# A change to a kernel

A Trainium2 kernel in raw Bass. Each change is traced through the code before it is run; then its result is given, and at the end why.

## The inputs

From the reference program:

~~~python
D_MODEL = 1024
BATCH = 1
SEQ = 1024
DEPTH = 1
DEC_BATCH = 8
DEC_SEQ = 4
PAST_LEN = 8192
PAGE_SIZE = 128
SSM_D_INNER = 1536
SSM_HEAD_DIM = 64
SSM_HEADS = SSM_D_INNER // SSM_HEAD_DIM
SSM_GROUPS = 4
SSM_HEADS_PER_GROUP = SSM_HEADS // SSM_GROUPS
SSM_STATE = 128
SSM_CONV = 4
SSM_CHUNK = 128
SSM_CONV_DIM = SSM_D_INNER + 2 * SSM_GROUPS * SSM_STATE
GM_WIDTH = 512
GM_GROUPS = 4
GM_GROUP_DIM = GM_WIDTH // GM_GROUPS
GM_CHUNK = 128
IN_DIM = SSM_D_INNER + SSM_CONV_DIM + SSM_HEADS + 2 * GM_WIDTH
MEM_LEN = 256
MEM_HEADS = 4
MEM_HEAD_DIM = D_MODEL // MEM_HEADS
MOE_GROUPS = 4
MOE_EXPERTS_PER_GROUP = 4
MOE_EXPERTS = MOE_GROUPS * MOE_EXPERTS_PER_GROUP
MOE_TOP_K = 2
MOE_D_FF = 512
MOE_BLOCK = 128
NORM_EPS = 1e-6
kernel_name = 'hybrid_ssd_gmlp_hmoe_decode_step'
~~~

The reference program's inputs, by name, type and shape:

~~~text
x_prompt: float32 [1, 1024, 1024]
x_sample: float32 [8, 4, 1024]
mem_prompt: float32 [1, 256, 1024]
state_ssm: float32 [1, 8, 24, 64, 128]
state_conv: float32 [1, 8, 3, 2560]
cache_mem_k: float32 [1, 8, 256, 4, 256]
cache_mem_v: float32 [1, 8, 256, 4, 256]
norm_mix: float32 [1, 1024]
w_in: float32 [1, 1024, 5144]
conv_w: float32 [1, 4, 2560]
conv_b: float32 [1, 2560]
dt_bias: float32 [1, 24]
a_log: float32 [1, 24]
d_skip: float32 [1, 24]
ssm_norm: float32 [1, 1536]
w_a_proj: float32 [1, 1536, 1024]
gm_ln_g: float32 [1, 512]
gm_ln_b: float32 [1, 512]
gm_ws: float32 [1, 4, 128, 128]
gm_bs: float32 [1, 4, 128]
w_b_proj: float32 [1, 512, 1024]
w_gate: float32 [1, 1024, 2048]
b_gate: float32 [1, 2048]
w_out: float32 [1, 1024, 1024]
norm_mem: float32 [1, 1024]
norm_memkv: float32 [1, 1024]
w_mem_q: float32 [1, 1024, 1024]
w_mem_k: float32 [1, 1024, 1024]
w_mem_v: float32 [1, 1024, 1024]
w_mem_o: float32 [1, 1024, 1024]
norm_ffn: float32 [1, 1024]
w_router_group: float32 [1, 1024, 4]
b_router_group: float32 [1, 4]
w_router_expert: float32 [1, 1024, 16]
b_router_expert: float32 [1, 4, 4]
w_expert_gate: float32 [1, 16, 1024, 512]
w_expert_up: float32 [1, 16, 1024, 512]
w_expert_down: float32 [1, 16, 512, 1024]
norm_final: float32 [1024]
~~~

## The kernel

This version passes the check below. Parts that the changes do not touch are left out, as marked.

~~~python
from contextlib import ExitStack
import numpy as np
import concourse.bass as bass
import concourse.mybir as mybir
from concourse.alu_op_type import AluOpType as ALU
ACT = mybir.ActivationFunctionType
AX = mybir.AxisListType.X
F32 = mybir.dt.float32
I32 = mybir.dt.int32
U32 = mybir.dt.uint32
F32R = mybir.dt.float32r
P = 128
BANK = 512
D = 1024
SEQ = 1024
NB, LS = 8, 4
NS = NB * LS
T = SEQ + NS
NC = SEQ // P
NT = NC + 1
TP = NT * P
DK = D // P
# ... lines 23 to 47 left out
    def __init__(self, eng, sem, base=0):
        self.eng, self.sem, self.base, self.n = eng, sem, base, 0
# ... lines 50 to 77 left out
    def sem(self, name):
        s = self.nc.alloc_semaphore(name)
        self.sems.append(s)
        return s
# ... lines 82 to 92 left out
    ps = g.psum
# ... lines 94 to 123 left out
def stage_norm(g, tag, x, gain, dst, tiles, x_dram=None):
    nc, ps = g.nc, g.psum
    RING = 3
# ... lines 127 to 192 left out
def matmul3(nc, out, ah, al, w_h, w_l, start, stop):
    nc.tensor.matmul(out, ah, w_h, start=start, stop=False)
    nc.tensor.matmul(out, ah, w_l, start=False, stop=False)
    return nc.tensor.matmul(out, al, w_h, start=False, stop=stop)
class TurnedIn:
    def __init__(self, g, at):
        self.w = g.alias32("t_w", [P, 2, DK, P], at)
        self.s_w = [g.sem(f"t_w_loaded{i}") for i in range(2)]
        self.w_in = g.d["w_in"][0].rearrange("(k p) n -> p k n", p=P)
    def load(self, sp, q, col):
        sp.dma_start(self.w[:, q], self.w_in[:, :, col]).then_inc(self.s_w[q], 16)
class RowsIn:
    RING = 3
# ... lines 206 to 217 left out
        self.sample = vec[:, 2 * P + H:2 * P + H + DK * NS].rearrange("p (k t) -> p k t", t=NS)
# ... lines 219 to 247 left out
def stage_rows(g, first):
    nc, ps = g.nc, g.psum
    hh, hl = g.hT_high, g.hT_low
    x, gr, w, w_in = first.x, first.gain, first.w, first.w_in
    RING = first.RING
    NZ = DI // BANK
    TA, TB = 6, 3
    with ExitStack() as ctx:
        wh = g.sb("r_w_high", [P, DK, BANK], F32R, ctx=ctx)
# ... lines 257 to 270 left out
        ah, al = g.acs_parts
# ... lines 272 to 274 left out
        s_w = [g.sem(f"r_w_loaded{i}") for i in range(2)]
        s_wdt = g.sem("r_wdt_loaded")
        s_spare = g.sem("r_spare_rows_zeroed")
        s_mm = g.sem("r_product")
# ... lines 279 to 295 left out
        PW, VB = 4, 5
        QC = P // NS
        sample = first.sample
# ... lines 299 to 310 left out
        def _(sp):
# ... lines 312 to 314 left out
            sp.dma_start(w[:, 1], w_in[:, :, first_col[1]:first_col[1] + BANK]).then_inc(s_w[1], 16)
# ... lines 316 to 323 left out
            for scr in (g.res_scr, g.h_scr):
                sp.dma_start(scr[TP:T + P, :], x[NS:2 * NS, NC % RING, :]).then_inc(s_spare, 16)
            for j in range(2, NZ + 1):
                sp.wait_ge(s_wl, PW * (j - 1))
                sp.wait_ge(s_mm, (j - 1) * NT)
                sp.dma_start(w[:, j % 2], w_in[:, :, first_col[j]:first_col[j] + BANK]).then_inc(s_w[j % 2], 16)
            sp.wait_ge(s_wl, PW * NZ)
            sp.wait_ge(s_mm, NZ * NT)
# ... lines 332 to 336 left out
            for i in range(2):
                sp.dma_start(g.acs_scr[2 * i], ah[:, i, :].bitcast(F32)).then_inc(s_ast, 16)
                sp.dma_start(g.acs_scr[2 * i + 1], al[:, i, :].bitcast(F32)).then_inc(s_ast, 16)
# ... lines 340 to 342 left out
        def _(pe):
            def turn(t):
                pe.wait_ge(s_xn, t + 1)
                if t >= 2:
                    pe.wait_ge(s_hl, t - 1)
                b = TB if t % 2 else TA
                for k in range(DK):
                    tr = nc.tensor.transpose(ps[:, b + k // 4, (k % 4) * P:(k % 4 + 1) * P],
                                             x[:, t % RING, k * P:(k + 1) * P], g.ident[:])
                tr.then_inc(s_tr, 1)
# ... lines 353 to 362 left out
            def sample_product(j, n):
                if j == 0:
                    pe.wait_ge(s_hr, 1)
                pe.wait_ge(s_ev, n - 2)
                for k in range(DK):
                    for i in range(QC):
                        mm = nc.tensor.matmul(ps[i * NS:(i + 1) * NS, n % 3, 0:P], sample[:, k, :],
                                              w[:, j % 2, k, i * P:(i + 1) * P], start=(k == 0), stop=(k == DK - 1))
                mm.then_inc(s_mm, 1)
            def product(j, c):
                n = j * NT + c
                if j == 0:
                    pe.wait_ge(s_hl, c + 1)
                if n >= 3:
                    pe.wait_ge(s_ev, n - 2)
                for k in range(DK):
                    if c == 0 and k % 2 == 0:
                        pe.wait_ge(s_wl, PW * j + k // 2 + 1)
                    if n == 0 and k == DK // 2:
                        turn(1)
                    mm = matmul3(nc, ps[:, n % 3, :], tile(hh, c)[:, k, :], tile(hl, c)[:, k, :], wh[:, k, :],
                                 wl[:, k, :], k == 0, k == DK - 1)
                    if c == NC - 1 and k % 2 and k < DK - 1:
                        mm.then_inc(s_wf, 1)
                mm.then_inc(s_mm, 1)
# ... lines 388 to 432 left out
        def _(act):
# ... lines 434 to 449 left out
            def sums_high():
# ... lines 451 to 453 left out
                nc.scalar.activation(ah[:, 0, :], src, ACT.Copy).then_inc(s_ahr, 1)
                act.wait_ge(s_alr, 1)
                nc.scalar.activation(ah[:, 1, :], ah[:, 0, :].bitcast(F32), ACT.Copy, scale=-1.0)
                nc.scalar.activation(al[:, 1, :], al[:, 0, :].bitcast(F32), ACT.Copy, scale=-1.0).then_inc(s_ahr, 1)
            def w_high(j):
                if j:
                    act.wait_ge(s_w[j % 2], 16 * ((j + 1) // 2))
                for p in range(PW):
                    if j and p < PW - 1:
                        act.wait_ge(s_wf, (j - 1) * (PW - 1) + p + 1)
                    elif j:
                        act.wait_ge(s_mm, j * NT - 1)
                    nc.scalar.activation(piece(wh, p), raw(j, p), ACT.Copy).then_inc(s_wh, 1)
            def w_high_first(p):
                act.wait_ge(first.s_w0[p], 16)
                nc.scalar.activation(piece(wh, p), raw(0, p), ACT.Copy).then_inc(s_wh, 1)
# ... lines 470 to 490 left out
            for j in range(NZ + 1):
                for c in range(NT):
# ... lines 493 to 497 left out
                    act.wait_ge(s_mm, n + 1)
# ... lines 499 to 510 left out
                    elif j:
                        m = n - NT
                        if m == 2:
                            act.wait_ge(s_vs, 16 * QC)
# ... lines 515 to 518 left out
                        act.dma_start(g.z_scr[c, :, (j - 1) * BANK:j * BANK], zs[:, m % 3, :]).then_inc(s_zst[m % 3], 16)
# ... lines 520 to 534 left out
        def _(dve):
            nc.vector.memset(g.acs[:, NC, :], 0.0)
            nc.vector.memset(dtT[:, T:TP], 0.0).then_inc(s_dte, 1)
# ... lines 538 to 547 left out
            def w_low_piece(j, p):
                dve.wait_ge(s_wh, j * PW + p + 1)
# ... lines 550 to 566 left out
            for c in range(2, NT):
                if c + 1 < NT:
                    normed(c + 1)
                if c == NC:
                    dve.wait_ge(s_hh, NT)
                    nc.vector.tensor_copy(sample, turned(c)[:, :, 0:NS]).then_inc(s_hr, 1)
# ... lines 573 to 609 left out
            nc.vector.tensor_tensor(al[:, 0, :], ps[0:H, 6:8, :].rearrange("p b t -> p (b t)"),
                                    ah[:, 0, :].bitcast(F32), ALU.subtract).then_inc(s_alr, 1)
            dve.wait_ge(s_ev, NT)
            def rows(c):
                return P if c < NC else NS
            for c in range(NT):
                n = rows(c)
                if c == NC:
                    dve.wait_ge(s_vs, 16 * QC)
# ... lines 619 to 647 left out
def stage_turned(g, first):
    nc, ps = g.nc, g.psum
    hh, hl = g.hT_high, g.hT_low
    WT, GB = 6, 7
    with ExitStack() as ctx:
        w, s_w = first.w, first.s_w
        wh = g.sb("t_w_high", [P, 2, DK, P], F32R, ctx=ctx)
# ... lines 655 to 663 left out
        s_mm = g.sem("t_product")
# ... lines 665 to 704 left out
        def _(pe):
            def tile(f):
# ... lines 707 to 714 left out
                mm.then_inc(s_mm, 1)
# ... lines 716 to 757 left out
        def _(act):
            act.sem_inc(s_pf, 2)
            def high(f, n, q):
                act.wait_ge(s_w[q], n * 16)
                nc.scalar.activation(wh[:, q], w[:, q], ACT.Copy).then_inc(s_wh, 1)
# ... lines 763 to 765 left out
            with act.Fori(0, CF // 2) as i:
                for q in range(2):
                    act.wait_ge(s_mm, i * 2 + q + 1)
# ... lines 769 to 785 left out
            for f in range(GMF):
                act.wait_ge(s_mm, CF + f + 1)
# ... lines 788 to 795 left out
        def _(dve):
# ... lines 797 to 802 left out
            def low(f, q):
                dve.wait_ge(s_wh, f + 1)
                nc.vector.tensor_tensor(wl[:, q], w[:, q], wh[:, q].bitcast(F32), ALU.subtract).then_inc(s_wl, 1)
# ... lines 806 to 865 left out
def stage_ssd(g):
    nc, ps = g.nc, g.psum
# ... lines 868 to 876 left out
    with ExitStack() as ctx:
# ... lines 878 to 895 left out
        w = g.sb("s_w", [P, 2, DK, P], ctx=ctx)
        wh = g.sb("s_w_high", [P, 2, DK, P], F32R, ctx=ctx)
# ... lines 898 to 912 left out
        s_w = [g.sem(f"s_w_loaded{i}") for i in range(2)]
# ... lines 914 to 935 left out
        def _(sp):
# ... lines 937 to 952 left out
            def load_w(i, q):
                sp.dma_start(w[:, q], w_gate[:, :, bass.ds(i * P, P)]).then_inc(s_w[q], 16)
# ... lines 955 to 992 left out
        def _(pe):
# ... lines 994 to 1013 left out
            def turn(c, gg):
                n, q = c * 4 + gg, gg % 2
                pe.wait_ge(s_yn, n + G + 1)
                pe.wait_ge(s_ye, n + 4)
                pe.wait_ge(s_xr, min(n + 5, STEPS) if isinstance(c, int) else n + 5)
                for j in range(3):
                    tr = nc.tensor.transpose(ps[:, TR, j * P:(j + 1) * P], yn[:, q, j * P:(j + 1) * P], g.ident[:])
                tr.then_inc(s_yt, 1)
# ... lines 1022 to 1066 left out
        def _(act):
# ... lines 1068 to 1072 left out
            def high(i, q, n):
                act.wait_ge(s_w[q], n * 16)
                nc.scalar.activation(wh[:, q], w[:, q], ACT.Copy).then_inc(s_wh, 1)
            def rows(c, gg):
                n, q = c * 4 + gg, gg % 2
                act.wait_ge(s_tx, n + 1)
                act.wait_ge(s_st, n + 1)
                nc.scalar.copy(xrb[:, q, :], ps[:, TR, :]).then_inc(s_xr, 1)
# ... lines 1081 to 1143 left out
        def _(dve):
# ... lines 1145 to 1147 left out
            def low(i, q):
                dve.wait_ge(s_wh, i + 1)
                nc.vector.tensor_tensor(wl[:, q], w[:, q], wh[:, q].bitcast(F32), ALU.subtract).then_inc(s_wl, 1)
# ... lines 1151 to 1236 left out
def stage_ssd_sample(g, merge):
    nc, ps, c = g.nc, g.psum, NC
    XW = R * HD
    gain = VEC["ssm_norm"]
    RING, OUTS, PT = 5, 3, 3
# ... lines 1242 to 1246 left out
    with ExitStack() as ctx:
# ... lines 1248 to 1319 left out
        def _(pe):
            own = g.ident[0:NS, 0:NS]
            for gg in range(G):
                rows = slice(gg * NS, (gg + 1) * NS)
# ... lines 1324 to 1351 left out
            def turn(u):
                pe.wait_ge(s_h0[u % RING], 16 * (u // RING + 1))
                if u < 2:
                    pe.wait_ge(s_xd, 1)
                    pe.wait_ge(s_xt, 1)
                    pe.wait_ge(s_bs, 1)
                else:
                    pe.wait_ge(s_hc, u - 1)
                for b in range(NB):
                    tr = nc.tensor.transpose(ps[:, TB[u % 2] + b // 4, (b % 4) * P:(b % 4 + 1) * P], h0[:, u % RING, b, :],
                                             g.ident[:])
                tr.then_inc(s_ht, 1)
# ... lines 1364 to 1433 left out
        def _(dve):
# ... lines 1435 to 1490 left out
            nc.vector.tensor_tensor(g.yT[:, :, SEQ:T].rearrange("p (g k) t -> p k g t", k=PT),
# ... lines 1492 to 1494 left out
class MergeIn:
    KT = XF + GMF
    KS = (slice(XF, KT), slice(0, XF))
    def __init__(self, g, at):
        self.g, self.at = g, at
        self.w = g.alias32("m_w", [P, self.KT, P], at)
        self.s_w = [g.sem(f"m_w_loaded{i}") for i in range(2)]
# ... lines 1502 to 1504 left out
    def load(self, sp, f, q):
        sp.dma_start(self.w[:, self.KS[q]], self.src[q][:, :, bass.ds(f * P, P)]).then_inc(self.s_w[q], 16)
def stage_merge(g, first, query_w):
    nc, ps, d = g.nc, g.psum, g.d
    yh, yl = g.y_parts
    uh, ul = g.u_parts
    KT, KS = first.KT, first.KS
    with ExitStack() as ctx:
        g.sb("m_w_place", [P, KT, P], ctx=ctx)
        w = first.w
        wh = g.sb("m_w_high", [P, KT, P], F32R, ctx=ctx)
        wl = g.sb("m_w_low", [P, KT, P], F32R, ctx=ctx)
        gt = g.sb("m_gates", [P, 2, T], ctx=ctx)
        mo = g.sb("m_out", [P, 2, T], ctx=ctx)
        s_w, s_yb, s_ho = first.s_w, first.s_yb, first.s_ho
# ... lines 1520 to 1523 left out
        s_mm = g.sem("m_product")
        s_pr = g.sem("m_gated")
        s_ad = g.sem("m_added")
# ... lines 1527 to 1531 left out
        def _(sp):
# ... lines 1533 to 1541 left out
            sp.wait_ge(s_ad, 1)
            gates(1)
            query_w(sp, s_qw)
            with sp.Fori(1, DK // 2) as i:
                for s in range(2):
# ... lines 1547 to 1549 left out
                    sp.wait_ge(s_ad, f)
# ... lines 1551 to 1557 left out
        def _(pe):
            def product(m, q, acts):
                ah, al = ((uh, ul), (yh, yl))[q]
                pe.wait_ge(s_wl, m + 3)
                pe.wait_ge(s_pr, m + 1)
                kt = XF if q else GMF
                for n in range(3):
                    x = slice(n * SLAB, (n + 1) * SLAB)
                    for k in range(kt):
                        if n == 0:
                            acts(k)
                        j = (0 if q else XF) + k
                        mm = matmul3(nc, ps[:, 3 * q + n, 0:SLAB], wh[:, j, :], wl[:, j, :], ah[:, k, x], al[:, k, x],
                                     k == 0, k == kt - 1)
                mm.then_inc(s_mm, 1)
            product(0, 0, lambda k: pe.wait_ge(s_sl, k + 1))
            product(1, 1, lambda k: pe.wait_ge(s_sl, GMF + k + 1))
            with pe.Fori(1, DK) as f:
                product(f * 2, 0, lambda k: None)
                product(f * 2 + 1, 1, lambda k: None)
        @block.scalar
        def _(act):
            def w_high(f, q):
                act.wait_ge(s_w[q], f * 16 + 16)
                act.wait_ge(s_mm, f * 2 + q + 1)
                nc.scalar.activation(wh[:, KS[q]], w[:, KS[q]], ACT.Copy, scale=0.5).then_inc(s_wh, 1)
            act.sem_inc(s_mm, 2)
# ... lines 1585 to 1594 left out
            def tile(i, s, more):
# ... lines 1596 to 1599 left out
                act.wait_ge(s_ad, f + 1)
                act.dma_start(g.merged_scr[f], mo[:, s, :]).then_inc(s_st[s], 16)
# ... lines 1602 to 1607 left out
        def _(dve):
            def w_low(f, q):
                dve.wait_ge(s_wh, f * 2 + q + 1)
                nc.vector.scalar_tensor_tensor(wl[:, KS[q]], w[:, KS[q]], 0.5, wh[:, KS[q]].bitcast(F32),
                                               ALU.mult, ALU.subtract).then_inc(s_wl, 1)
            def gated(f, q):
                dve.wait_ge(s_mm, f * 2 + q + 3)
# ... lines 1615 to 1634 left out
        def _(pool):
            with pool.Fori(0, DK // 2) as i:
                for s in range(2):
# ... lines 1638 to 1640 left out
                    nc.gpsimd.tensor_tensor(mo[:, s, :], gt[:, 0, :], gt[:, 1, :], ALU.add).then_inc(s_ad, 1)
def stage_out_query(g, x, x_dram, w, qT, qT_at, kv_at):
    nc, ps, d = g.nc, g.psum, g.d
    wv = d["w_out"][0].rearrange("(k p) n -> p k n", p=P)
# ... lines 1645 to 1650 stand in the diff
        act_T, al = g.R1T, g.R1_low
        ah = g.sb("v_act_high", [P, DK, T], F32R, ctx=ctx)
# ... lines 1653 to 1656 left out
        uh = g.sb("v_q_w_high", [P, 2, DK, P], F32R, ctx=ctx)
        ul = g.sb("v_q_w_low", [P, 2, DK, P], F32R, ctx=ctx)
# ... lines 1659 to 1664 stand in the diff
        s_sq, s_ms, s_rs, s_xn, s_tr, s_hh, s_hl = (g.sem("v_" + n) for n in (
            "squared", "mean", "rstd", "normed", "turned", "h_high", "h_low"))
        s_uh, s_ul, s_um, s_pf = (g.sem("v_q_" + n) for n in ("w_high", "w_low", "product", "read"))
        block = ctx.enter_context(nc.Block("out_query"))
        def cols(c):
# ... lines 1670 to 1675 stand in the diff
            return slice(n * SLAB, (n + 1) * SLAB)
        def turned(c):
            return ps[:, TB:TB + 2, :].rearrange("p b (k t) -> p (b k) t", t=P)[:, :, 0:rows(c)]
        @block.sync
        def _(sp):
# ... lines 1681 to 1688 stand in the diff
                if i:
                    sp.wait_ge(s_z, 1)
# ... lines 1691 to 1696 stand in the diff
                for q in range(2):
                    sp.wait_ge(s_ul, i * 2 + q + 1)
                    sp.dma_start(uw[:, q], wq[:, :, bass.ds(i * 2 * P + q * P, P)]).then_inc(s_uw[q], 16)
        @block.gpsimd
        def _(pool):
            nc.gpsimd.memset(x[:, NT - 1, :], 0.0).then_inc(s_z, 1)
            nc.gpsimd.memset(act_T[:, :, T:TP], 0.0).then_inc(s_az, 1)
            for c in range(NT):
                pool.wait_ge(s_sq, c + 1)
                nc.gpsimd.tensor_scalar(ss[:, c:c + 1], ss[:, c:c + 1], 1.0 / D, EPS, ALU.mult, ALU.add).then_inc(s_ms, 1)
                pool.wait_ge(s_ms, c + 1)
# ... lines 1708 to 1715 stand in the diff
                    pe.wait_ge(s_ad, n - MB + 1)
# ... lines 1717 to 1725 stand in the diff
                pe.wait_ge(s_xn, c + 1)
                pe.wait_ge(s_hl, c)
                for k in range(DK):
                    tr = nc.tensor.transpose(ps[:, TB + k // 4, (k % 4) * P:(k % 4 + 1) * P],
                                             xn[:, c % 2, k * P:(k + 1) * P], g.ident[:])
                tr.then_inc(s_tr, 1)
            def query(f, q, first):
                pe.wait_ge(s_ul, f + 3)
                pe.wait_ge(s_pf, f + 1)
                for n in range(3):
                    if first:
                        pe.wait_ge(s_ad, 2 * NT - 1 + min(n, 1))
                        if n == 1:
                            turn(NT - 1)
                        pe.wait_ge(s_hl, 3 * n + 3)
                    for k in range(DK):
# ... lines 1742 to 1751 stand in the diff
            query(0, 0, True)
            query(1, 1, False)
            with pe.Fori(1, DK // 2) as i:
                for q in range(2):
                    query(i * 2 + q, q, False)
        @block.scalar
        def _(act):
            act.sem_inc(s_pf, 2)
            def w_high(j, p):
                if j:
                    act.wait_ge(s_w[j][p], 16)
                if j and p < PW - 1:
                    act.wait_ge(s_wf, p + 1)
                elif j:
                    act.wait_ge(s_mm, NT)
                nc.scalar.activation(piece(wh, p), piece(w, p), ACT.Copy).then_inc(s_wh, 1)
            def high(c):
                if c % TPP == 0:
                    act.wait_ge(s_a[c // TPP], 16)
                nc.scalar.activation(ah[:, :, cols(c)], act_T[:, :, cols(c)], ACT.Copy).then_inc(s_ah, 1)
            def square(c):
                act.wait_ge(s_ad, NT + c + 1)
                if c >= 2:
                    act.wait_ge(s_tr, c - 1)
                nc.scalar.activation(xn[:, c % 2, :], x[:, c, :], ACT.Square, accum_out=ss[:, c:c + 1]).then_inc(s_sq, 1)
            def h_high(c):
                act.wait_ge(s_tr, c + 1)
                nc.scalar.activation(ah[:, :, cols(c)], turned(c), ACT.Copy).then_inc(s_hh, 1)
# ... lines 1780 to 1782 left out
            def write(i, q):
                act.wait_ge(s_um, i * 2 + q + 1)
                nc.scalar.activation(qT[:, i * 2 + q, 0:T].rearrange("p (n t) -> p n t", t=SLAB),
                                     ps[:, 3 * q:3 * q + 3, 0:SLAB], ACT.Copy).then_inc(s_pf, 1)
            w_high(0, 0)
# ... lines 1788 to 1794 stand in the diff
            for q in range(2):
                q_high(0, q)
# ... lines 1797 to 1809 left out
        def _(dve):
            dve.sem_inc(s_ul, 2)
            def w_low(j, p):
                dve.wait_ge(s_wh, j * PW + p + 1)
                nc.vector.tensor_tensor(piece(wl, p), piece(w, p), piece(wh, p).bitcast(F32),
                                        ALU.subtract).then_inc(s_wl, 1)
            def low(c):
# ... lines 1817 to 1827 stand in the diff
                                               ALU.mult, ALU.mult).then_inc(s_xn, 1)
            def h_low(c):
                dve.wait_ge(s_hh, c + 1)
                nc.vector.tensor_tensor(al[:, :, cols(c)], turned(c), ah[:, :, cols(c)].bitcast(F32),
# ... lines 1832 to 1834 left out
                nc.vector.tensor_tensor(ul[:, q], uw[:, q], uh[:, q].bitcast(F32), ALU.subtract).then_inc(s_ul, 1)
            w_low(0, 0)
# ... lines 1837 to 1856 stand in the diff
            for c in range(NT - 2, NT):
                h_low(c)
# ... lines 1859 to 1861 left out
def stage_memory(g, kT, vr):
    nc, ps, d = g.nc, g.psum, g.d
    wkv = [d[n][0].rearrange("(k p) n -> p k n", p=P) for n in ("w_mem_k", "w_mem_v")]
    KT, PB, RING, PW = 0, 4, 4, 4
    with ExitStack() as ctx:
        w = g.sb("k_w", [P, RING, 2, BANK], ctx=ctx)
        wh = g.sb("k_w_high", [P, 2, DK, BANK], F32R, ctx=ctx)
        wl = g.sb("k_w_low", [P, 2, DK, BANK], F32R, ctx=ctx)
# ... lines 1870 to 1873 left out
        s_w = [g.sem(f"k_w_loaded{i}") for i in range(RING)]
# ... lines 1875 to 1877 left out
        s_wh, s_wl, s_mm, s_ev, s_tr, s_ka = (g.sem("k_" + x) for x in (
            "w_high", "w_low", "product", "read", "turned", "kT_lower"))
# ... lines 1880 to 1887 left out
        def _(sp):
            def load_w(i):
                j, p = i // PW, i % PW
                if i >= RING:
                    sp.wait_ge(s_wl, i - RING + 1)
                src = wkv[j // 2][:, 2 * p:2 * p + 2, (j % 2) * BANK:(j % 2 + 1) * BANK]
                sp.dma_start(w[:, i % RING], src).then_inc(s_w[i % RING], 16)
# ... lines 1895 to 1897 left out
            for i in range(4 * PW):
# ... lines 1899 to 1913 left out
        def _(pe):
# ... lines 1915 to 1920 left out
            def product(n):
                j, t = n // MT, n % MT
                pe.wait_ge(s_ml, min(n + 1, MT))
                if n >= 4:
                    pe.wait_ge(s_ev, n - 3)
                for k in range(DK):
                    if t == 0 and k % 2 == 0:
                        pe.wait_ge(s_wl, PW * j + k // 2 + 1)
                    mm = matmul3(nc, ps[:, PB + n % 4, :], mh[:, k, t * P:(t + 1) * P], ml_[:, k, t * P:(t + 1) * P],
                                 wh[:, j % 2, k, :], wl[:, j % 2, k, :], k == 0, k == DK - 1)
                mm.then_inc(s_mm, 1)
            for t in range(MT):
                turn_mem(t)
            for n in range(6):
                product(n)
# ... lines 1936 to 1941 left out
            for n in range(6, 8):
                product(n)
        @block.scalar
        def _(act):
            def w_high(j, p):
                i = j * PW + p
                act.wait_ge(s_w[i % RING], 16 * (i // RING + 1))
                if j >= 2:
                    act.wait_ge(s_mm, MT * (j - 1))
                nc.scalar.activation(part(wh, j, p), raw(i), ACT.Copy).then_inc(s_wh, 1)
            def read(n):
                j, t = n // MT, n % MT
                act.wait_ge(s_mm, n + 1)
                dst = (krp, vr)[j // 2][:, t, (j % 2) * BANK:(j % 2 + 1) * BANK]
# ... lines 1956 to 1965 left out
            for p in range(PW):
                w_high(1, p)
            for n in range(8):
                read(n)
                if n in (1, 3):
                    for p in range(PW):
# ... lines 1972 to 1977 left out
        def _(dve):
            def w_low(j, p):
                i = j * PW + p
                dve.wait_ge(s_wh, i + 1)
                nc.vector.tensor_tensor(part(wl, j, p), raw(i), part(wh, j, p).bitcast(F32), ALU.subtract).then_inc(s_wl, 1)
# ... lines 1983 to 1994 left out
            for j in range(1, 4):
                for p in range(PW):
# ... lines 1997 to 2000 left out
def stage_attention(g, qT, kT, vr, oT, mem_o):
    nc, ps, d = g.nc, g.psum, g.d
# ... lines 2003 to 2006 left out
    with ExitStack() as ctx:
# ... lines 2008 to 2030 left out
        def _(sp):
# ... lines 2032 to 2042 left out
            for j in range(2):
                sp.dma_start(mem_o[:, j], wv[:, :, j * BANK:(j + 1) * BANK]).then_inc(s_mo, 16)
            sp.wait_ge(s_mo, 32)
        @block.gpsimd
        def _(pool):
            nc.gpsimd.memset(oT[:, :, T:TP], 0.0)
        @block.tensor
        def _(pe):
# ... lines 2051 to 2060 left out
            def turn(m):
                pe.wait_ge(s_pn, m + 1)
                pe.wait_ge(s_pc, m)
                for i in range(2):
                    for t in range(MT):
                        tr = nc.tensor.transpose(ps[:, PT, i * ML + t * P:i * ML + (t + 1) * P],
                                                 pr[:, m % 2, i, t * P:(t + 1) * P], g.ident[:])
                tr.then_inc(s_pt, 1)
# ... lines 2069 to 2093 left out
            def sample_scores(n):
                pe.wait_ge(t_kv, n + 1)
                pe.wait_ge(t_pc, n)
                for h in range(MH):
                    for k in range(2):
                        mm = nc.tensor.matmul(ps[h * NS:(h + 1) * NS, SS, 0:ML], qT[:, 2 * h + k, SEQ:T],
# ... lines 2100 to 2116 left out
            for m in range(PAIRS):
# ... lines 2118 to 2120 left out
                turn(m)
# ... lines 2122 to 2174 left out
        def _(dve):
# ... lines 2176 to 2234 left out
            nc.vector.tensor_copy(oT[:, :, SEQ:T].rearrange("p (h k) t -> p h k t", k=2),
                                  ps[:, SS, 0:2 * P].rearrange("p (k h t) -> p h k t", k=2, t=NS))
def stage_o_router(g, act_T, w, x, m):
    nc, ps, d = g.nc, g.psum, g.d
# ... lines 2239 to 2244 stand in the diff
        wl = g.sb("o_w_low", [P, DK, BANK], F32R, ctx=ctx)
        ah = g.sb("o_act_high", [P, DK, TP], F32R, ctx=ctx)
        al = g.R1_low
# ... lines 2248 to 2286 left out
        s_gr, s_w, s_xst = g.sem("o_gain_loaded"), g.sem("o_w_loaded"), [g.sem(f"o_xg_stored{i}") for i in range(2)]
        s_res = [g.sem(f"o_residual_stored{i}") for i in range(NT)]
        s_mm, s_ad, s_ah, s_al, s_wh, s_wl, s_wf = (g.sem("o_" + n) for n in (
            "product", "added", "act_high", "act_low", "w_high", "w_low", "w_parts_used"))
# ... lines 2291 to 2302 left out
        def _(sp):
            sp.dma_start(gr[:], g.flat["norm_ffn"].partition_broadcast(P)).then_inc(s_gr, 16)
            with nc.allow_non_contiguous_dma(reason="20 columns of the routers"):
                sp.dma_start(wr[:, :, 0:NG], d["w_router_group"][0].rearrange("(k p) n -> p k n", p=P)).then_inc(s_w, 16)
                sp.dma_start(wr[:, :, NG:NR], d["w_router_expert"][0].rearrange("(k p) n -> p k n", p=P)).then_inc(s_w, 16)
            sp.dma_start(rb[:, 0:NG], g.flat["b_router_group"].partition_broadcast(P)).then_inc(s_w, 16)
            sp.dma_start(rb[:, NG:NR], g.flat["b_router_expert"].partition_broadcast(P)).then_inc(s_w, 16)
            for t in range(NT):
                sp.wait_ge(s_ad, NT + t + 1)
# ... lines 2312 to 2328 left out
        def _(pool):
# ... lines 2330 to 2334 left out
            nc.gpsimd.iota(spare[:], [[1, 1]], T, 1, **it)
# ... lines 2336 to 2343 left out
            for t in range(NT):
                pool.wait_ge(s_sq, t + 1)
                nc.gpsimd.tensor_scalar(ss[:, t:t + 1], ss[:, t:t + 1], 1.0 / D, EPS, ALU.mult, ALU.add).then_inc(s_ms, 1)
                pool.wait_ge(s_ms, t + 1)
# ... lines 2348 to 2353 stand in the diff
                    pe.wait_ge(s_al, c + 1)
                if n >= MB:
                    pe.wait_ge(s_ad, n - MB + 1)
                for k in range(DK):
                    if c == 0 and k % 2 == 0:
# ... lines 2359 to 2365 stand in the diff
                pe.wait_ge(s_xg, t + 1)
                if t:
                    copied(pe, t - 1)
                for k in range(DK):
                    tr = nc.tensor.transpose(ps[:, TQ + k // 4, (k % 4) * P:(k % 4 + 1) * P],
                                             xg[:, t % 2, k * P:(k + 1) * P], g.ident[:])
                tr.then_inc(s_tr, 1)
            def logits(t):
                copied(pe, t)
                for k in range(DK):
# ... lines 2376 to 2386 stand in the diff
                    logits(c - 3)
            turn(NT - 2)
            logits(NT - 3)
            turn(NT - 1)
# ... lines 2391 to 2403 left out
        def _(act):
            def w_high(j, p):
# ... lines 2406 to 2412 stand in the diff
            def square(t):
                act.wait_ge(s_ad, NT + t + 1)
# ... lines 2415 to 2422 left out
                nc.scalar.copy(hT[:, t % 2].rearrange("p k t -> p (k t)"),
                               ps[:, TQ:TQ + 2, :].rearrange("p b t -> p (b t)")).then_inc(s_ha, 1)
# ... lines 2425 to 2431 stand in the diff
            for t in range(NT):
# ... lines 2433 to 2441 left out
        def _(dve):
            ch = Chain(dve, s_v)
            tt, ts = nc.vector.tensor_tensor, nc.vector.tensor_scalar
            def w_low(j, p):
                dve.wait_ge(s_wh, j * PW + p + 1)
                tt(piece(wl, p), piece(w[:, j], p), piece(wh, p).bitcast(F32), ALU.subtract).then_inc(s_wl, 1)
# ... lines 2448 to 2453 stand in the diff
                o = x[:, c, j * BANK:(j + 1) * BANK]
                tt(o, o, ps[:, n % MB, :], ALU.add).then_inc(s_ad, 1)
# ... lines 2456 to 2471 left out
                ch.done(tt(o, o, tile4(sc[:, 3, :]), ALU.is_equal))
# ... lines 2473 to 2488 stand in the diff
            turned(NT - 2)
# ... lines 2490 to 2550 left out
            ch.done(ts(val[:], val[:], -float(T), None, ALU.add))
# ... lines 2552 to 2560 left out
PC = DK * FF // 2
PIECES = 6
# ... lines 2563 to 2575 left out
def stage_experts(g, m):
    nc, ps, d = g.nc, g.psum, g.d
    X, GA, UP, HT, DN = 0, 2, 3, 4, 5
    with ExitStack() as ctx:
        raw, s_w = g.pieces, g.s_piece
        wh = g.sb("e_w_high", [P, PIECES, PC], F32R, ctx=ctx)
# ... lines 2582 to 2584 left out
        rows = g.sb("e_rows", [P, 1], U32, ctx=ctx)
# ... lines 2586 to 2636 left out
        def _(pool):
# ... lines 2638 to 2646 left out
            def finish(b):
                pool.wait_ge(s_oc, b + 1)
                pool.sem_inc(s_go, 1)
                nc.gpsimd.tensor_copy(rows[:], tab[:, bass.ds(b, 1)]).then_inc(s_rw, 1)
                pool.wait_ge(s_rw, b + 1)
                pool.sem_inc(s_go, 1)
                nc.gpsimd.indirect_dma_start(
                    out=g.res_scr, out_offset=bass.IndirectOffsetOnAxis(ap=rows[:, 0:1], axis=0),
# ... lines 2655 to 2667 left out
        def _(pe):
            pe.sem_inc(s_xt, 1)
            def turn(b):
                pe.wait_ge(s_x, b * 16 + 16)
                pe.wait_ge(s_xl, b)
                for k in range(DK):
                    tr = nc.tensor.transpose(ps[:, X + k // 4, (k % 4) * P:(k % 4 + 1) * P],
                                             xb[:, k * P:(k + 1) * P], g.ident[:])
                tr.then_inc(s_xt, 1)
            def product(bank, ah, al, p, kt, n, col, split):
                for k in range(kt):
                    half = k // (kt // 2)
                    if k % (kt // 2) == 0:
                        split(half)
                    q, at = p + half, (k % (kt // 2)) * n + col
                    w_h, w_l = wh[:, q, at:at + BANK], wl[:, q, at:at + BANK]
                    nc.tensor.matmul(ps[:, bank, :], ah[:, k, :], w_h, start=(k == 0), stop=False)
                    nc.tensor.matmul(ps[:, bank, :], ah[:, k, :], w_l, start=False, stop=False)
                    mm = nc.tensor.matmul(ps[:, bank, :], al[:, k, :], w_h, start=False, stop=(k == kt - 1))
                return mm
            def hidden(e, b):
                pe.wait_ge(s_xl, b + 1)
                pe.wait_ge(s_sg, b)
                product(GA, xh, xl, 0, DK, FF, 0, lambda i: pe.wait_ge(s_wl, e * GU + 1 + i)).then_inc(s_g, 1)
                pe.wait_ge(s_h, b)
                product(UP, xh, xl, 2, DK, FF, 0, lambda i: pe.wait_ge(s_wl, e * GU + 3 + i)).then_inc(s_u, 1)
# ... lines 2694 to 2727 left out
        def _(act):
# ... lines 2729 to 2734 left out
            def high(e, p):
                act.wait_ge(s_w[p], e * 16 + 16)
                copy_(wh[:, p, :], raw[:, p, :]).then_inc(s_wh, 1)
            def high_down(e, p):
                act.wait_ge(s_w[p], e * 16 + 16)
                copy_(wh[:, p, :], raw[:, p, :]).then_inc(s_dh, 1)
# ... lines 2741 to 2836 left out
def stage_final(g, x, m):
    nc = g.nc
    RING = 3
    with ExitStack() as ctx:
# ... lines 2841 to 2849 left out
        def rows(c):
            return P if c < NC else NS
        @block.sync
        def _(sp):
            for c in range(NT):
                sp.dma_start(x[0:rows(c), c, :], g.res_scr[c * P:c * P + rows(c), :]).then_inc(s_l[c], 16)
                if c == 0:
                    sp.dma_start(gf[:], g.flat["norm_final"].partition_broadcast(P)).then_inc(s_g, 16)
            for c in range(NT):
                sp.wait_ge(s_y, c + 1)
                dst = g.out["y_p"][c * P:(c + 1) * P, :] if c < NC else g.out["y_s"]
                sp.dma_start(dst, y[0:rows(c), c % RING, :]).then_inc(s_o[c % RING], 16)
# ... lines 2862 to 2895 left out
def build(nc, d, out, stages=99):
# ... lines 2897 to 2908 left out
    g.merged_scr = nc.dram_tensor("merged_scr", [DK, P, T], F32, kind="Internal").ap()
# ... lines 2910 to 2912 left out
    with g.ctx as top:
# ... lines 2914 to 2945 left out
        with ExitStack() as mix:
# ... lines 2947 to 2989 left out
            def query_w(sp, done):
                wv = d["w_out"][0].rearrange("(k p) n -> p k n", p=P)
                for p in range(4):
                    sp.dma_start(query_raw[:, 2 * p:2 * p + 2, :], wv[:, 2 * p:2 * p + 2, 0:BANK]).then_inc(done, 16)
# ... lines 2994 to 3039 left out
~~~

## The check

Each version is built for the chip and then run in the instruction-level simulator with its race detector on. The run must end, and the outputs must be finite and agree with the reference within bounds. A version can fail by a data race, a semaphore race, a deadlock, NaN or inf, wrong values, a read of memory that it has not written, or a refusal by the build. The simulator fills memory that was never written with NaN and refuses most reads of bytes that still belong to an earlier tile. The race detector takes semaphore waits and drains, with what follows from them, as order. Queue order serves between TensorE's matmuls and transposes, except in the row-tile case below; on another engine it does not order a compute instruction's write after an earlier compute instruction's read, whatever the distance. It also counts as data races, when nothing orders them, two engines on one PSUM bank and 32-partition quadrant, reads included; two matmuls from different row tiles of one tiling mode into one bank and quadrant; and two Pool instructions in which different Q7 cores both read or both write the same 16 partitions, the cores being counted from each operand's start partition. A wait on an engine's compute instruction covers its earlier compute instructions. Most reads of SBUF or PSUM bytes last written under another tensor's name are refused, padding included.

## Change 1, to the kernel above

~~~diff
--- before.py
+++ after.py
@@ -1645,6 +1645,7 @@
     wq = d["w_mem_q"][0].rearrange("(k p) n -> p k n", p=P)
     PW, AP_, MB, TB = 4, 3, 4, 6
     TPP = NT // AP_
+    QC = P // NS
     with ExitStack() as ctx:
         wh = g.alias("v_w_high", [P, DK, BANK], qT_at + DK * BANK * 4)
         wl = g.alias("v_w_low", [P, DK, BANK], kv_at)
@@ -1659,6 +1660,7 @@
         s_w = [[g.sem(f"v_w_loaded{j}_{p}") for p in range(PW)] for j in range(2)]
         s_x, s_gr = g.sem("v_x_loaded"), g.sem("v_gain_loaded")
         s_a = [g.sem(f"v_act_loaded{i}") for i in range(AP_)]
+        s_as = g.sem("v_sample_act_loaded")
         s_uw = [g.sem(f"v_q_w_loaded{i}") for i in range(2)]
         s_z, s_az, s_mm, s_ad, s_ah, s_al, s_wh, s_wl, s_wf = (g.sem("v_" + n) for n in (
             "x_padded", "act_padded", "product", "added", "act_high", "act_low", "w_high", "w_low", "w_parts_used"))
@@ -1670,6 +1672,8 @@
             return slice(c * P, min((c + 1) * P, T))
         def rows(c):
             return P if c < NC else NS
+        def order(j, c):
+            return j * NT + (c if j else (c + 1) % NT)
         def piece(t, p):
             return t[:, 2 * p:2 * p + 2, :].rearrange("p k n -> p (k n)")
         def slab(n):
@@ -1681,8 +1685,10 @@
             def load_w(j, p):
                 sp.dma_start(w[:, 2 * p:2 * p + 2, :], wv[:, 2 * p:2 * p + 2, j * BANK:(j + 1) * BANK]).then_inc(s_w[j][p], 16)
             def load_act(i):
-                lo, hi = i * TPP * P, min((i + 1) * TPP * P, T)
+                lo, hi = i * TPP * P, min((i + 1) * TPP * P, NC * P)
                 sp.dma_start(act_T[:, :, lo:hi], g.merged_scr[:, :, lo:hi].rearrange("k p t -> p k t")).then_inc(s_a[i], 16)
+            with nc.allow_non_contiguous_dma(reason="32 sample tokens"):
+                sp.dma_start(act_T[:, :, NC * P:T], g.merged_scr[:, :, NC * P:T].rearrange("k p t -> p k t")).then_inc(s_as, 16)
             for i in range(AP_):
                 load_act(i)
             for i, (dst, src) in enumerate(x_dram):
@@ -1691,6 +1697,7 @@
                 sp.dma_start(dst, src).then_inc(s_x, 16)
             for p in range(PW):
                 sp.wait_ge(s_wl, p + 1)
+                sp.wait_ge(s_mm, 1)
                 load_w(1, p)
             sp.dma_start(gr[:], g.flat["norm_mem"].partition_broadcast(P)).then_inc(s_gr, 16)
             with sp.Fori(0, DK // 2) as i:
@@ -1708,8 +1715,16 @@
                 nc.gpsimd.tensor_tensor(ss[:, c:c + 1], ss[:, c:c + 1], g.mhalf[:, 0:1], ALU.pow).then_inc(s_rs, 1)
         @block.tensor
         def _(pe):
+            def sample_product(j, n):
+                if n >= MB:
+                    pe.wait_ge(s_ad, n - MB + 1)
+                for k in range(DK):
+                    for i in range(QC):
+                        mm = nc.tensor.matmul(ps[i * NS:(i + 1) * NS, n % MB, 0:P], act_T[:, k, NC * P:T],
+                                              w[:, k, i * P:(i + 1) * P], start=(k == 0), stop=(k == DK - 1))
+                mm.then_inc(s_mm, 1)
             def product(j, c):
-                n = j * NT + c
+                n = order(j, c)
                 if j == 0:
                     pe.wait_ge(s_al, c + 1)
                 if n >= MB:
@@ -1717,9 +1732,9 @@
                 for k in range(DK):
                     if c == 0 and k % 2 == 0:
                         pe.wait_ge(s_wl, PW * j + k // 2 + 1)
-                    mm = matmul3(nc, ps[0:rows(c), n % MB, :], ah[:, k, cols(c)], al[:, k, cols(c)], wh[:, k, :],
+                    mm = matmul3(nc, ps[:, n % MB, :], ah[:, k, cols(c)], al[:, k, cols(c)], wh[:, k, :],
                                  wl[:, k, :], k == 0, k == DK - 1)
-                    if j == 0 and c == NT - 1 and k % 2 and k < DK - 1:
+                    if j == 0 and c == NC - 1 and k % 2 and k < DK - 1:
                         mm.then_inc(s_wf, 1)
                 mm.then_inc(s_mm, 1)
             def turn(c):
@@ -1742,10 +1757,17 @@
                         mm = matmul3(nc, ps[:, 3 * q + n, 0:SLAB], uh[:, q, k, :], ul[:, q, k, :],
                                      ah[:, k, slab(n)], al[:, k, slab(n)], k == 0, k == DK - 1)
                 mm.then_inc(s_um, 1)
-            for c in range(NT):
+            pe.wait_ge(s_as, 16)
+            sample_product(0, order(0, NC))
+            for c in range(NC):
                 product(0, c)
             for c in range(NT):
-                product(1, c)
+                if c < NC:
+                    product(1, c)
+                else:
+                    for p in range(PW):
+                        pe.wait_ge(s_w[1][p], 16)
+                    sample_product(1, order(1, c))
                 if c >= 2:
                     turn(c - 2)
             turn(NT - 2)
@@ -1788,7 +1810,7 @@
             high(0)
             for p in range(1, PW):
                 w_high(0, p)
-            for c in range(1, NT):
+            for c in range(1, NC):
                 high(c)
             for p in range(PW):
                 w_high(1, p)
@@ -1817,11 +1839,17 @@
                 dve.wait_ge(s_ah, c + 1)
                 nc.vector.tensor_tensor(al[:, :, cols(c)], act_T[:, :, cols(c)], ah[:, :, cols(c)].bitcast(F32),
                                         ALU.subtract).then_inc(s_al, 1)
+            def add_sample(j, n):
+                dve.wait_ge(s_mm, n + 1)
+                for i in range(QC):
+                    o = x[0:NS, NC, j * BANK + i * P:j * BANK + (i + 1) * P]
+                    op = nc.vector.tensor_tensor(o, o, ps[i * NS:(i + 1) * NS, n % MB, 0:P], ALU.add)
+                op.then_inc(s_ad, 1)
             def add(j, c):
-                n = j * NT + c
+                n = order(j, c)
                 dve.wait_ge(s_mm, n + 1)
-                o = x[0:rows(c), c, j * BANK:(j + 1) * BANK]
-                nc.vector.tensor_tensor(o, o, ps[0:rows(c), n % MB, :], ALU.add).then_inc(s_ad, 1)
+                o = x[:, c, j * BANK:(j + 1) * BANK]
+                nc.vector.tensor_tensor(o, o, ps[:, n % MB, :], ALU.add).then_inc(s_ad, 1)
             def normed(c):
                 dve.wait_ge(s_rs, c + 1)
                 nc.vector.scalar_tensor_tensor(xn[:, c % 2, :], x[:, c, :], ss[:, c:c + 1], gr[:],
@@ -1837,20 +1865,24 @@
             low(0)
             for p in range(1, PW):
                 w_low(0, p)
-            for c in range(1, NT):
+            for c in range(1, NC):
                 low(c)
             dve.wait_ge(s_x, 16 * len(x_dram))
-            for c in range(NT - 1):
+            add_sample(0, order(0, NC))
+            for c in range(NC - 1):
                 add(0, c)
             for p in range(PW):
                 w_low(1, p)
-            add(0, NT - 1)
+            add(0, NC - 1)
             dve.wait_ge(s_wl, 2 * PW)
             for q in range(2):
                 q_low(q, q)
             dve.wait_ge(s_gr, 16)
             for c in range(NT):
-                add(1, c)
+                if c < NC:
+                    add(1, c)
+                else:
+                    add_sample(1, order(1, c))
                 if c >= 2:
                     h_low(c - 2)
                 normed(c)
@@ -2239,6 +2271,7 @@
     NR = NG + NE
     PW, MB, TQ, LG, PR, CN, TB = 4, 4, 4, 6, 7, 0, 1
     NCOL = NBLK + 1
+    QC = P // NS
     PAIRS = 2 * NT
     with ExitStack() as ctx:
         wh = g.sb("o_w_high", [P, DK, BANK], F32R, ctx=ctx)
@@ -2348,6 +2381,14 @@
                 nc.gpsimd.tensor_tensor(ss[:, t:t + 1], ss[:, t:t + 1], g.mhalf[:, 0:1], ALU.pow).then_inc(s_rstd, 1)
         @block.tensor
         def _(pe):
+            def sample_product(j, n):
+                if n >= MB:
+                    pe.wait_ge(s_ad, n - MB + 1)
+                for k in range(DK):
+                    for i in range(QC):
+                        mm = nc.tensor.matmul(ps[i * NS:(i + 1) * NS, n % MB, 0:P], act_T[:, k, NC * P:T],
+                                              w[:, j, k, i * P:(i + 1) * P], start=(k == 0), stop=(k == DK - 1))
+                mm.then_inc(s_mm, 1)
             def product(j, c):
                 n = j * NT + c
                 if j == 0:
@@ -2359,7 +2400,7 @@
                         pe.wait_ge(s_wl, PW * j + k // 2 + 1)
                     mm = matmul3(nc, ps[:, n % MB, :], tile(ah, c)[:, k, :], tile(al, c)[:, k, :], wh[:, k, :],
                                  wl[:, k, :], k == 0, k == DK - 1)
-                    if j == 0 and c == NT - 1 and k % 2 and k < DK - 1:
+                    if j == 0 and c == NC - 1 and k % 2 and k < DK - 1:
                         mm.then_inc(s_wf, 1)
                 mm.then_inc(s_mm, 1)
             def turn(t):
@@ -2376,11 +2417,15 @@
                     mm = nc.tensor.matmul(ps[:, LG, t * NR:(t + 1) * NR], hT[:, t % 2, k, :], wr[:, k, :],
                                           start=(k == 0), stop=(k == DK - 1))
                 mm.then_inc(s_lt, 1)
-            for c in range(NT):
+            for c in range(NC):
                 product(0, c)
+            sample_product(0, NC)
             pe.wait_ge(s_w, 64)
             for c in range(NT):
-                product(1, c)
+                if c < NC:
+                    product(1, c)
+                else:
+                    sample_product(1, NT + c)
                 if c >= 2:
                     turn(c - 2)
                 if c >= 3:
@@ -2406,7 +2451,7 @@
                 if j and p < PW - 1:
                     act.wait_ge(s_wf, p + 1)
                 elif j:
-                    act.wait_ge(s_mm, NT)
+                    act.wait_ge(s_mm, NC)
                 nc.scalar.activation(piece(wh, p), piece(w[:, j], p), ACT.Copy).then_inc(s_wh, 1)
             def act_high(c):
                 nc.scalar.activation(tile(ah, c), tile(act_T, c), ACT.Copy).then_inc(s_ah, 1)
@@ -2425,7 +2470,7 @@
             act_high(0)
             for p in range(PW):
                 w_high(0, p)
-            for c in range(1, NT):
+            for c in range(1, NC):
                 act_high(c)
             for p in range(PW):
                 w_high(1, p)
@@ -2448,6 +2493,12 @@
             def act_low(c):
                 dve.wait_ge(s_ah, c + 1)
                 tt(tile(al, c), tile(act_T, c), tile(ah, c).bitcast(F32), ALU.subtract).then_inc(s_al, 1)
+            def add_sample(j, n):
+                dve.wait_ge(s_mm, n + 1)
+                for i in range(QC):
+                    o = x[0:NS, NC, j * BANK + i * P:j * BANK + (i + 1) * P]
+                    op = nc.vector.tensor_tensor(o, o, ps[i * NS:(i + 1) * NS, n % MB, 0:P], ALU.add)
+                op.then_inc(s_ad, 1)
             def add(j, c):
                 n = j * NT + c
                 dve.wait_ge(s_mm, n + 1)
@@ -2473,16 +2524,20 @@
             act_low(0)
             for p in range(PW):
                 w_low(0, p)
-            for c in range(1, NT):
+            for c in range(1, NC):
                 act_low(c)
-            for c in range(NT):
-                if c == NT - 1:
+            for c in range(NC):
+                if c == NC - 1:
                     for p in range(PW):
                         w_low(1, p)
                 add(0, c)
+            add_sample(0, NC)
             dve.wait_ge(s_gr, 16)
             for t in range(NT):
-                add(1, t)
+                if t < NC:
+                    add(1, t)
+                else:
+                    add_sample(1, NT + t)
                 if t >= 2 and t % 2:
                     turned(t - 2)
                 normed(t)
~~~

### Trace

1. Hunks in order.
   - `stage_out_query`: adds `QC = P // NS` = 4, semaphore `s_as`, and `order(j, c)`.
   - SP: `load_act` stops at column 1024, a new DMA loads columns 1024:1056, and `load_w(1, p)` gains `sp.wait_ge(s_mm, 1)`.
   - PE: adds `sample_product`, renumbers `product`, moves `s_wf` to c = 7, and puts the sample tile first in half 0 and last in half 1.
   - ACT and DVE: split tiles 0..7 only, and `add_sample` is new.
   - `stage_o_router`: the same idea with the sample at n = 8 and n = 17. The final `w_high` wait becomes `s_mm >= NC`, and the split loops stop at 7.

2. Numbering in out_query. `order(0, 8)` = 9 % 9 = 0, `order(0, 0)` = 1, `order(0, 7)` = 8, and `order(1, c)` = 9 + c. PE issues n = 0 (sample), 1..8, 9..16, 17 (sample). DVE adds `add_sample(0, 0)`, then n = 1..7, then n = 8 after `w_low(1, p)`, then 9..17. Both streams ascend, so s_mm = n + 1 and s_ad = n + 1 name the right tile.

3. Is the activation loaded for the first sample product? `s_as` receives one DMA of 16 and PE waits for 16. That DMA fills `act_T[:, :, 1024:1056]`. `load_act(2)` covers 768 to min(1152, 1024) = 1024, so the ranges neither overlap nor leave a gap. The Pool memset begins at T = 1056. Runs are 32 floats, contiguous. `high(c)` waits on `s_a[0..2]` at c = 0, 3, 6, and tiles 0..7 lie within those loads.

4. Is `w` ready and kept? Half 0 is loaded by `query_w` in merge. The old `w_high(0, p)` reads it without a load wait, and the wait in merge is among the left-out lines. Now PE is an extra reader of raw `w`. The overwrite `load_w(1, p)` waits `s_wl >= p + 1` (the ACT and DVE readers) and `s_mm >= 1`. The latter is incremented by the last matmul of sample n = 0, which covers the earlier ones. The WAR is ordered.
   For half 1, PE waits 16 on each of the four `s_w[1][p]` before `sample_product(1, 17)`. Each has one increment in this half.

5. Could something write over `w` or `act_T` before n = 17? The alias offset `qT_at + DK * BANK * 4` raises the question for qT. Its first write is `write(0, 0)` after `s_um >= 1`, from `query(0, 0, True)`, which PE issues after the sample product. TensorE completes matmuls in program order, so that is covered. The placement of `xn`, `uw` and `gr` is left out, and no printed line puts them over these bytes.

6. Banks in out_query. n = 4 (product(0, 3)) waits s_ad >= 1, which is the add of sample n = 0 in bank 0. n = 8 waits 5, n = 17 waits 14 (n = 13, same bank 1). In `query`, bank 0 waits for s_ad 17 (n = 16) and bank 1 for 18 (n = 17). `add_sample` increments on the fourth op, covering the other three. The turned tiles use banks 6 and 7.

7. Do the four interleaved accumulation groups clear each other? Outputs are partitions 0:32, 32:64, 64:96, 96:128, columns 0:128 of one bank. The Trainium skill's PSUM page says that on trn2 the first matmul of a group clears bits only in the quadrants it writes, so four groups open at once are independent. All have K = 128, so there are no distinct row tiles. Values: the stationary [128, 32] and moving [128, 128] operands give [32, 128], and block i holds output columns i*128 onward. `add_sample` takes block i into `x[0:NS, NC, j*512 + i*128 ...]`. The mapping agrees.

8. Is the add legal? Each op has one SBUF input and one PSUM input, with SBUF start 0 and PSUM start 32i. The VectorE page's refusal concerns differing starts among SBUF inputs, and its hang needs two SBUF tensor inputs. Neither applies. The four outputs are disjoint, and j = 0 and j = 1 use different halves of x, so there is no dependency between them on the queue.

9. The split buffers. `w_high(1, p)` for p = 0..2 waits s_wf p + 1, from product(0, 7) at k = 1, 3, 5. p = 3 waits s_mm 9, which is exactly n = 8, product(0, 7). `w_low` follows `s_wh`. The sample product uses no `wh`. DVE has added n = 0..7 before waiting in `w_low(1, p)`. product(0, 7) needs only s_ad 5, so there is no cycle. SP's wait on s_mm 1 needs only `s_as`, issued first on SP.

10. Who reads `ah`, `al` columns 1024:1056, no longer split? `query` slab 2 reads 704:1056 after `s_hl >= 9`. `h_high(8)` and `h_low(8)` write those columns first. Half 1 for c <= 7 reads only its own tile, and `h_high(c)` waits `s_tr`, incremented after product(1, c). No unwritten read appears here.

11. Rows 32..127 of `x[:, 8]` are read by square and norm. Pool zeroes them in out_query and add never touched them there. In the router the old add put the padded product on them, zero from `memset(oT[:, :, T:TP], 0.0)`. Leaving them alone keeps zero, under the same tensor.

12. Router counts. Half 0 gives n = 0..7 then the sample at 8, half 1 gives 9..16 then 17. `w_high(1, 3)` waits s_mm 8, which is product(0, 7). PE sample n = 8 waits s_ad 5. DVE has done adds 0..6 (7) before blocking in `w_low(1, p)`, and ACT can finish it because product(0, 7) needs only s_ad 4. Then add(0, 7) and `add_sample(0, 8)` follow. product(1, 0), n = 9, needs s_ad 6. Would square be early? It waits NT + t + 1 = 10 for t = 0, after add n = 9. At t = 8 it waits for 18, the last sample add.

13. Router operands. `act_T[:, k, 1024:1056]` is written by attention's final copy to `oT[:, :, SEQ:T]`. `w[:, j]` is `mem_o`, and attention's SP waits `s_mo` 32. Raw `w` and `act_T` now live until n = 17 rather than until the splits. Whether the left-out prefetch of expert pieces or `xg` shares those bytes is not printed, and nothing shown writes there. LG and TQ banks are 4..6. The reuse of banks 0 and 1 lies in left-out lines, with the last tile numbers unchanged.

14. Precision: the sample now goes through plain fp32 products of unsplit operands, with no dropped low-by-low term. This is the form `stage_rows` also prints.

15. Weighing. No ordering, count or mapping fault was found. The riskiest new access is PE's read of raw `w` in out_query against the reload of half 1, closed by `sp.wait_ge(s_mm, 1)`. The remaining doubt is an unseen alias over `w` or `act_T`, whose lifetimes grew. The forecast is that the version passes.

Verdict before the run: it passes the check (chance of passing: 83 in 100).

### Result

The version read memory that it had not written, or went out of bounds.

~~~text
RuntimeError: Attempt to read data for sbuf tensor v_w_7042 (id: 123) accessed memory that's potentially conflicting with
  - v_q_w_low (line 67, 
~~~

## Trying a fix

The message, cut after "line 67,", refuses a read of `v_w_7042` whose bytes conflict with `v_q_w_low`; 7042 and id 123 belong to `v_w`. `v_q_w_low` is `ul`, written by `q_low`. DVE calls `q_low(0, 0)` and `q_low(1, 1)` once `s_wl` reaches 8, when the last split of raw `w` is over; that sufficed while the splits were its last readers. The change adds `sample_product(1, order(1, c))`, which reads raw `w` at n = 17, after `ul` has likely been written over it. Step 5 cleared only qT of this. The repair must put both `q_low` calls after that product. Placing them behind DVE's half-1 loop does so: `add_sample` there waits for `s_mm` 18, and no tile number changes. No printed router line shows such a write.

~~~diff
--- before.py
+++ after.py
@@ -1875,7 +1875,4 @@
                 w_low(1, p)
             add(0, NC - 1)
-            dve.wait_ge(s_wl, 2 * PW)
-            for q in range(2):
-                q_low(q, q)
             dve.wait_ge(s_gr, 16)
             for c in range(NT):
@@ -1887,4 +1884,7 @@
                     h_low(c - 2)
                 normed(c)
+            dve.wait_ge(s_wl, 2 * PW)
+            for q in range(2):
+                q_low(q, q)
             for c in range(NT - 2, NT):
                 h_low(c)
~~~

`s_mm` 18 comes from the last matmul that reads raw `w`, so both writes of `ul` now follow it. `query(0, 0, True)` waits for `s_ul` 3 later, but DVE's loop up to `normed(8)` needs only turns 0 to 6, all issued before that query, so no cycle arises. The remaining risk is the router, where raw `w` and `act_T` also live longer and left-out lines may reuse their bytes. A pass is more likely than not. Chance of passing: 69 in 100.

The patched version passed the check.

The run shows that it is enough to put both `q_low` calls behind the half-1 sample product. It does not show that both had to move, as the try said: the message names `v_q_w_low` as a whole, and no printed line shows where `w` lies against its two halves. The patched version was not run on a chip. It cures the fault and keeps the whole change. The first two low splits of the query weights now come after every half-1 product. No run tested the router's hunks alone.

## Why change 1 failed

The order is forced, not a matter of timing. DVE issues `q_low` before every half-1 add, and the wait there, `dve.wait_ge(s_wl, 2 * PW)`, does not cover the sample product. PE's n = 17 waits for `s_ad` 14, an increment that DVE makes only after `q_low`. So the read always meets overwritten bytes.

Before the change, the last readers of half 1 of `w` were the splits: `s_wl` 8 covered DVE's, and ACT's through `s_wh`.

The rule is the check's: most reads of bytes last written under another tensor's name are refused, this matmul's read of `w` among them. A chip would be harmed too: by the code's order PE would multiply by query-weight low parts where the tensors overlap, giving wrong sample rows.

The trace in hindsight. Step 5 went wrong. It asked what could overwrite `w`, then listed qT, `xn`, `uw` and `gr` and closed with "no printed line puts them over these bytes". It never named `ul` or `uh`, and took the absence of a printed placement as safety.

The printed hint was `dve.wait_ge(s_wl, 2 * PW)` directly before `q_low(q, q)`. DVE waiting there for its own splits suggests that `q_low` overwrites something the splits read. With that suspicion, step 6's own figure, n = 17 waiting for `s_ad` 14, places `q_low` before the read.

Step 4 checked for half 1 only the wait after the load (`s_w[1][p]`), not what ends that half's life. Step 15 then ranked the half-0 read of `w` against the reload of half 1 as riskiest, and left the unseen alias over `w`, which was the fault, as a remaining doubt. The counts in steps 2, 6, 9 and 12 hold.

To carry over. When a change gives a staging buffer a later reader, look for every write into its bytes, under any tensor's name, that was released by the old last reader's semaphore or by a signal that follows from it, here `s_wl` before `q_low`. A wait by an engine on its own increments before writing a differently named tensor can be a sign of shared bytes.
